# A change to a kernel

A Trainium2 kernel in raw Bass. Each change is traced through the code before it is run; then its result is given, and at the end why.

## The inputs

From the reference program:

~~~python
D_MODEL = 1024
BATCH = 1
SEQ = 256
DEPTH = 2
CHUNK = 64
POOL_WIDTH = D_MODEL // 4
POOL_WINDOWS = (2, 4, 8, 16)
POOL_GROUPS = len(POOL_WINDOWS)
POOL_GROUP_DIM = POOL_WIDTH // POOL_GROUPS
CONV_WIDTH = D_MODEL // 4
CONV_KERNEL = 31
ATTN_HEADS = 8
HEAD_DIM = 64
ATTN_WIDTH = ATTN_HEADS * HEAD_DIM
N_BRANCH = 3
Q_BLOCK = 128
D_FF = 2816
N_EXPERTS = 8
TOP_K = 2
D_FF_EXPERT = 3584
EPS = 1e-6
N_DENSE = (DEPTH + 1) // 2
N_MOE = DEPTH // 2
OFF_POOL = 0
OFF_CONV = OFF_POOL + POOL_WIDTH
OFF_Q = OFF_CONV + 2 * CONV_WIDTH
OFF_K = OFF_Q + ATTN_WIDTH
OFF_V = OFF_K + ATTN_WIDTH
OFF_F = OFF_V + ATTN_WIDTH
OFF_G = OFF_F + ATTN_HEADS
IN_COLS = OFF_G + N_BRANCH * D_MODEL
kernel_name = "hybrid_pool_conv_fox_moe_trunk"
_drawn_inputs = setup_inputs
def setup_inputs(seed: int = 0) -> dict:
    key = jax.random.key(seed)
    ks = jax.random.split(key, 32)
    L, D = DEPTH, D_MODEL
    nrm = lambda k, shape, fan_in: jax.random.normal(k, shape, jnp.float32) * (fan_in ** -0.5)
    gain = lambda k, shape: 1.0 + 0.05 * jax.random.normal(k, shape, jnp.float32)
    small = lambda k, shape: 0.02 * jax.random.normal(k, shape, jnp.float32)
    return {
        "x": jax.random.normal(ks[0], (BATCH, SEQ, D), jnp.float32),
        "g_mix": gain(ks[1], (L, D)),
        "w_in": nrm(ks[2], (L, D, IN_COLS), D),
        "b_gate": small(ks[3], (L, N_BRANCH * D)),
        "b_forget": jax.random.uniform(ks[4], (L, ATTN_HEADS), jnp.float32, 1.0, 6.0),
        "pool_w": nrm(ks[5], (L, POOL_GROUPS, POOL_GROUP_DIM, POOL_GROUP_DIM), POOL_GROUP_DIM),
        "pool_scale": gain(ks[6], (L, POOL_WIDTH)),
        "conv_w": nrm(ks[7], (L, CONV_KERNEL, CONV_WIDTH), CONV_KERNEL),
        "conv_b": small(ks[8], (L, CONV_WIDTH)),
        "conv_ln_g": gain(ks[9], (L, CONV_WIDTH)),
        "conv_ln_b": small(ks[10], (L, CONV_WIDTH)),
        "q_norm_g": gain(ks[11], (L, HEAD_DIM)),
        "k_norm_g": gain(ks[12], (L, HEAD_DIM)),
        "w_br_pool": nrm(ks[13], (L, POOL_WIDTH, D), POOL_WIDTH),
        "w_br_conv": nrm(ks[14], (L, CONV_WIDTH, D), CONV_WIDTH),
        "w_br_attn": nrm(ks[15], (L, ATTN_WIDTH, D), ATTN_WIDTH),
        "w_out": nrm(ks[16], (L, D, D), D),
        "g_ffn": gain(ks[17], (L, D)),
        "ffn_w1": nrm(ks[18], (N_DENSE, D, D_FF), D),
        "ffn_w3": nrm(ks[19], (N_DENSE, D, D_FF), D),
        "ffn_w2": nrm(ks[20], (N_DENSE, D_FF, D), D_FF),
        "router_w": nrm(ks[21], (N_MOE, D, N_EXPERTS), D),
        "exp_w1": nrm(ks[22], (N_MOE, N_EXPERTS, D, D_FF_EXPERT), D),
        "exp_w3": nrm(ks[23], (N_MOE, N_EXPERTS, D, D_FF_EXPERT), D),
        "exp_w2": nrm(ks[24], (N_MOE, N_EXPERTS, D_FF_EXPERT, D), D_FF_EXPERT),
    }
def setup_inputs(seed=0):
    import zlib
    import numpy as np
    out = dict(_drawn_inputs(seed))
    spreads = {}
    factors = {'b_gate': 2.678, 'conv_ln_b': 2.748, 'k_norm_g': 3.007}
    for name, (base, spread) in spreads.items():
        noise = np.random.default_rng([zlib.crc32(name.encode()), seed]).standard_normal(out[name].shape)
        drawn = base * np.exp(spread * noise) if base else spread * noise
        out[name] = __import__('jax').numpy.asarray(drawn.astype(out[name].dtype))
    for name, factor in factors.items():
        out[name] = (out[name] * factor).astype(out[name].dtype)
    return out
~~~

## The kernel

This version passes the check below. Parts that the changes do not touch are left out, as marked.

~~~python
from contextlib import ExitStack
import numpy as np
import concourse.bass as bass
from concourse import mybir
F32 = mybir.dt.float32
F32R = mybir.dt.float32r
I32 = mybir.dt.int32
U32 = mybir.dt.uint32
ALU = mybir.AluOpType
ACT = mybir.ActivationFunctionType
AX_X = mybir.AxisListType.X
P = 128
D = 1024
KC = D // P
S = 256
TT = S // P
DEPTH = 2
HEADS = 8
HD = 64
# ... lines 20 to 23 left out
OFF_POOL, OFF_CONV, OFF_Q, OFF_K, OFF_V, OFF_F, OFF_G = 0, 256, 768, 1280, 1792, 2304, 2312
D_FF = 2816
D_EXP = 3584
EXPERTS = 8
# ... lines 28 to 31 left out
PIECE = 2048
SLOT = PIECE + 8 * HEADS
C_IDENT, C_HALVES, C_UPTO, C_ONES, C_AFTER, C_BEFORE, C_MASK, C_IOTA, C_POOL = range(9)
N_CONST = C_POOL + 3 * len(WINDOWS)
A_GMIX, A_GFFN, A_BGATE, A_PSCALE, A_CONVW, A_CONVB, A_LNG, A_LNB, A_QG, A_KG, A_BF = (
    0, 8, 16, 40, 42, 104, 106, 108, 110, 111, 112)
# ... lines 38 to 44 stand in the diff
DENSE_PIECES = 3 * DENSE_BLOCKS
EXP_BLOCKS = D_EXP // 512
JOB_PIECES = 6 * EXP_BLOCKS
WIDE = 3
BASE = [0, MIX_PIECES + DENSE_PIECES]
DENSE0 = MIX_PIECES
MOE0 = BASE[1] + MIX_PIECES
UNITS = 37
ACT_UNITS = [0, 1, 3, 8] + list(range(9, 21))
DVE_UNITS = [2, 4, 5, 6, 7] + list(range(21, 37))
UNIT_PIECE = list(range(21)) + [21] * 4 + [22] * 4 + [23] * 2 + [24] * 2 + list(range(25, 29))
UNIT_BANK = [0, 1, 2, 4, 5, 0, 1, 2, 4] + [u % 3 for u in range(9, 21)] + [0, 1, 4, 5, 2, 0, 1, 4, 5, 2, 0, 1] + [0, 1, 2, 1]
UNIT_BEFORE = [max((v for v in range(u) if UNIT_BANK[v] == UNIT_BANK[u]), default=None) for u in range(UNITS)]
UNIT_LAST = [u + 1 == UNITS or UNIT_PIECE[u + 1] != UNIT_PIECE[u] for u in range(UNITS)]
PARTS = UNIT_LAST.count(False)
PAIRS = EXPERTS // 2
WRITTEN = PAIRS - 1
# ... lines 62 to 70 stand in the diff
TAPS_AHEAD = {12: 2, 13: 3, 14: 2, 15: 3, 16: 3, 17: 2}
HIGH_ORDER = {0: 1, 4: 2, 5: 3, 6: 4, 2: 5, 7: 6}
LOW_ORDER = {0: 1, 4: 2, 5: 3, 6: 4, 2: 5, 7: 6}
# ... lines 74 to 85 left out
def trunk(nc, xt, consts, params, w_in, w_br_pool, w_br_conv, w_br_attn, w_out,
          ffn_w1, ffn_w3, ffn_w2, exp_w1, exp_w3, exp_w2, out):
    with ExitStack() as ctx:
        def sb(name, shape, dt=F32):
            return ctx.enter_context(nc.sbuf_tensor(name, shape, dt))
        def sem(name):
            return ctx.enter_context(nc.semaphore(name))
        bank = [ctx.enter_context(nc.psum_tensor(f"bank{i}", [P, 512], F32)) for i in range(8)]
# ... lines 94 to 96 left out
        wh = [sb(f"w_high{i}", [P, SLOT], F32R) for i in range(RING)]
        xT = sb("xT", [P, KC, S])
        hf = sb("h_full", [P, KC, S])
# ... lines 100 to 107 stand in the diff
        hgH = sb("hg_high", [P, KC, 2 * P], F32R)
        hgL = sb("hg_low", [P, KC, 2 * P], F32R)
        sb("fill_h", [P, 48])
        cst = sb("cst", [P, N_CONST, P])
        par = sb("par", [P, DEPTH, N_PARAM])
        rt = sb("rt", [P, 512])
        rinv = sb("rinv", [P, 512])
# ... lines 115 to 121 stand in the diff
            fg = mb("fg", [P, 6, TT * HEADS])
            negmax = mb("negmax", [P, 2, 2])
            psum_ = mb("prob_sum", [P, 2, 2])
            pinv = mb("prob_inv", [P, 2, 2])
            half = mb("half_bias", [P, 24])
            yH = mb("y_high", [P, 8, S], F32R)
            yL = mb("y_low", [P, 8, S], F32R)
# ... lines 129 to 143 left out
        xgf = gate[:, 0:8, :]
# ... lines 145 to 162 left out
        htH = sb("ht_high", [P, TT, D], F32R)
        htL = sb("ht_low", [P, TT, D], F32R)
# ... lines 165 to 168 left out
        ysH = sb("ys_high", [P, D], F32R)
        ysL = sb("ys_low", [P, D], F32R)
# ... lines 171 to 177 stand in the diff
        wt = sb("wt", [P, 4, TT])
        pick = sb("pick", [P, 2, TT, 8])
        tmp8 = sb("tmp8", [P, TT, 8])
        cnt = sb("cnt", [P, 6, 8])
        over = sb("over", [P, EXTRA_JOBS, 8])
        jobs = sb("jobs", [P, 3, TT, 14])
        jobf = sb("jobf", [P, 16])
# ... lines 185 to 187 left out
        names = """const_in gains_in second_in first_high first_low second_high second_low high_done split_done used
            squares square_sums norm_stats norm_root norm_h h_high_done h_low_done norm_step norm_row norm_col xg_high xg_low xg_full
            f_soft nlf_zero rows_zero nlf_in consts_r head_rows bias_sum bias_high bias_low unit_part ln_taps unit_used_act unit_used_dve
# ... lines 191 to 199 stand in the diff
        first_in = [sem(f"first_in{m}") for m in range(3)]
        x_in = [sem(f"x_in{m}") for m in range(4)]
        raw_in = [sem(f"raw_in{i}") for i in range(RING)]
        def C(i, n=1):
            return cst[:, i:i + n, :].rearrange("p a b -> p (a b)")
        def A(l, i, n=1):
            return par[:, l, i:i + n]
        ident = C(C_IDENT)
        def fold(ap, k):
            return ap.rearrange("p (k n) -> p k n", k=k)
# ... lines 210 to 229 left out
        def split_high(act, c, r=0):
            act.wait_ge(raw_in[c % RING], r * 16 + 16 * (c // RING + 1))
            nc.scalar.activation(slot(wh, c), slot(raw, c), ACT.Copy).then_inc(s["high_done"], 1)
# ... lines 233 to 239 left out
        def products(pe, dst, terms, start=True, stop=True):
            for i, (lh, ll, rh, rl) in enumerate(terms):
                pe.matmul(dst, lh, rh, start=start and i == 0, stop=False)
                pe.matmul(dst, lh, rl, start=False, stop=False)
                last = pe.matmul(dst, ll, rh, start=False, stop=stop and i == len(terms) - 1)
            return last
# ... lines 246 to 320 left out
        def _(pool):
# ... lines 322 to 328 left out
            for l in range(DEPTH):
# ... lines 330 to 333 left out
                for m in range(4):
                    pool.wait_ge(s["unit_used_dve"], len(DVE_UNITS) * l + DVE_UNITS.index(25 + m) + 1)
                    dst = hf[:, 2 * m:2 * m + 2, :]
# ... lines 337 to 342 left out
            for i, (name, count) in enumerate((("m_ptout", 1), ("m_yhigh", 2), ("m_ylow", 2), ("m_comb", 4), ("m_add", 4))):
                nc.gpsimd.memset(none_yet[:, i:i + 1], 0.0).then_inc(s[name], count)
        @block.scalar
        def _(act):
            def root_table():
                nc.scalar.activation(warm, warm, ACT.Sqrt)
            def squares(nn, m):
                x_ready(act, nn, m)
                nc.scalar.activation(hf[:, 2 * m:2 * m + 2, :], xT[:, 2 * m:2 * m + 2, :],
                                     ACT.Square).then_inc(s["squares"], 1)
            def x_scaled(nn, m):
                x_ready(act, nn, m)
                for k in (2 * m, 2 * m + 1):
# ... lines 356 to 373 stand in the diff
                                     scale=1.0 / D).then_inc(s["norm_root"], 1)
                for c in ahead:
                    split_high(act, c)
                for g in range(4):
                    if nn == 0 and g == 2:
                        split_high(act, 3)
                    act.wait_ge(s["norm_h"], 8 * nn + 2 * g + 2)
                    nc.scalar.activation(hH[:, 2 * g:2 * g + 2, :], hf[:, 2 * g:2 * g + 2, :],
                                         ACT.Copy).then_inc(s["h_high_done"], 1)
            def mixer(l):
# ... lines 384 to 402 left out
                def merged_high(m):
                    act.wait_ge(s["merged"], 4 * l + m + 1)
                    nc.scalar.activation(hH[:, 2 * m:2 * m + 2, :], hf[:, 2 * m:2 * m + 2, :], ACT.Copy,
                                         scale=0.5).then_inc(s["merged_high"], 1)
                for n in range(3, MIX_PIECES):
# ... lines 408 to 470 left out
                    if n == 6:
                        unit_ready(act, l, 3)
                        nc.scalar.activation(cs[:].rearrange("p c t -> p (c t)"), bank[UNIT_BANK[3]][:], ACT.Tanh,
                                             scale=0.5).then_inc(s["unit_used_act"], 1)
                    if 8 <= n <= 11:
# ... lines 476 to 480 left out
                        nc.scalar.activation(rt[:], bank[6 + u % 2][:], ACT.Sqrt,
                                             bias=A(0, A_EPS64 if q else A_EPS),
                                             scale=1.0 if q else 1.0 / HD).then_inc(s["qk_root"], 1)
# ... lines 484 to 496 left out
                if l == 0:
                    for m in range(4):
                        x_scaled(1, m)
                        if m < 3:
                            split_high(act, DENSE0 + m)
                    root_table()
# ... lines 503 to 513 stand in the diff
                    if first:
                        act.wait_ge(s["d_scaled"], 2)
# ... lines 516 to 520 left out
                    nc.scalar.activation(gH2 if last else gH[:], gu[:], ACT.Copy).then_inc(s["d_high"], 1)
# ... lines 522 to 541 left out
            def experts():
                act.wait_ge(s["norm_stats"], 4)
                for t in range(TT):
                    ins = nc.scalar.activation(root2[:, t:t + 1], bank[(3, 6)[t]][:, 0:1], ACT.Sqrt, bias=A(0, A_EPS),
# ... lines 546 to 571 stand in the diff
                        nc.scalar.activation(ysH[:, 512 * h:512 * h + 512], bank[2 + h][:],
                                             ACT.Copy).then_inc(s["m_yhigh"], 1)
                def t_high(count, a):
                    act.wait_ge(s["m_t"], count)
                    nc.scalar.activation(geH[:, 512 * a:512 * a + 512], bank[TURN_BANKS[a]][:], ACT.Copy).then_inc(s["m_high"], 1)
# ... lines 577 to 586 stand in the diff
                    first = isinstance(j, int) and j == 0
                    if not first:
# ... lines 589 to 595 stand in the diff
                        for k in range(2):
                            split_high(act, c + k, r0)
                        if i == WIDE - 1:
                            act.wait_ge(s["m_permt"], j + 1)
                            nc.scalar.activation(permT[:], bank[4][:, 0:S], ACT.Copy).then_inc(s["m_ptout"], 1)
# ... lines 601 to 636 left out
            for m in range(4):
                x_scaled(0, m)
                act.wait_ge(first_in[m] if m < 3 else raw_in[0], 16)
                at = slice(m * (PIECE // 4), m * (PIECE // 4) + PIECE // 4)
# ... lines 641 to 643 left out
            nc.scalar.activation(wh[1][:, 0:SLOT // 2], raw[1][:, 0:SLOT // 2], ACT.Copy).then_inc(s["second_high"], 1)
            act.wait_ge(raw_in[1], 16)
            nc.scalar.activation(wh[1][:, SLOT // 2:], raw[1][:, SLOT // 2:], ACT.Copy).then_inc(s["high_done"], 1)
# ... lines 647 to 651 left out
        def _(dve):
            steps = [0]
            def step(ins):
                ins.then_inc(s["dve_step"], 1)
# ... lines 656 to 665 stand in the diff
                dve.wait_ge(s["norm_step"], nn + 1)
                def low(g):
                    dve.wait_ge(s["h_high_done"], 4 * nn + g + 1)
                    nc.vector.tensor_tensor(hL[:, 2 * g:2 * g + 2, :], hf[:, 2 * g:2 * g + 2, :],
                                            hH[:, 2 * g:2 * g + 2, :].bitcast(F32),
                                            ALU.subtract).then_inc(s["h_low_done"], 1)
# ... lines 672 to 680 left out
            def x_scaled_low(nn, m):
                dve.wait_ge(s["xg_high"], 4 * nn + m + 1)
                for k in (2 * m, 2 * m + 1):
                    ins = nc.vector.scalar_tensor_tensor(
                        out=yL[:, k, :], in0=xT[:, k, :], scalar=A(nn // 2, (A_GMIX, A_GFFN)[nn % 2] + k),
                        in1=yH[:, k, :].bitcast(F32), op0=ALU.mult, op1=ALU.subtract)
                ins.then_inc(s["xg_low"], 1)
            def mixer(l):
# ... lines 689 to 755 left out
                for n in range(3, MIX_PIECES):
# ... lines 757 to 846 left out
                    if n == 9:
                        dve.wait_ge(s["act_step"], 2 * l + 2)
                        dve.wait_ge(s["nlf_zero"], l + 1)
                        for at in (0, 32):
                            nc.vector.tensor_tensor(nlf[:, :, at:at + 8], fg[:, 3, :].rearrange("p (t h) -> p t h", t=TT),
                                                    fg[:, 4, :].rearrange("p (t h) -> p t h", t=TT),
                                                    ALU.subtract).then_inc(s["nlf_in"], 1)
                        nc.vector.tensor_tensor(sel8[:], ident[:, 0:8], ident[:, 32:40],
                                                ALU.add).then_inc(s["head_rows"], 1)
                    if n == 12:
                        dve.wait_ge(s["bias_high"], l + 1)
                        nc.vector.tensor_tensor(crow[32:64, :], bank[6][32:64, 0:384], crow[32:64, :].bitcast(F32),
                                                ALU.subtract).then_inc(s["bias_low"], 1)
                    run_taps(TAPS_AT.get(n, 0))
                for m in range(4):
                    if l == 0 and m == 2:
                        nc.vector.memset(zero[:].bitcast(F32), 0.0).then_inc(s["zeros"], 1)
# ... lines 864 to 872 stand in the diff
                def block_steps(par_, before, last=False, first=False):
                    if last:
                        dve.wait_ge(s["d_low"], before)
                    if first:
                        both = rinv[:, 0:S].unsqueeze(1).to_broadcast([P, 2, S])
                        dve.wait_ge(s["used"], DENSE0 + 2)
                        for m, b in enumerate((0, 2)):
                            at = slice(m * S, m * S + S)
                            nc.vector.tensor_tensor(sl[:, at], bank[b][:, at], rinv[:, 0:S], ALU.mult).then_inc(s["d_scaled"], 1)
# ... lines 882 to 921 left out
            def ht_low(f):
                t, half_ = GROUPS[f]
                cols = slice(512 * half_, 512 * half_ + 512)
                dve.wait_ge(s["ht_high"], f + 1)
                nc.vector.scalar_tensor_tensor(out=htL[:, t, cols], in0=bank[XG_BANKS[f]][:], scalar=rtok[:, t:t + 1],
# ... lines 927 to 969 stand in the diff
                stepped()
                step(nc.vector.reciprocal(wt[:, 3, :], wt[:, 2, :]))
                stepped()
# ... lines 973 to 981 left out
            def extra_columns(q):
                for k in range(EXTRA_JOBS):
                    step(nc.vector.tensor_tensor(tmp8[:], jobs[:, q, :, 0:8],
                                                 over[:, k, :].unsqueeze(1).to_broadcast([P, TT, 8]), ALU.mult))
                    stepped()
                    step(nc.vector.tensor_reduce(jobs[:, q, :, 8 + k:9 + k], tmp8[:], AX_X, ALU.add))
# ... lines 988 to 994 stand in the diff
                step(nc.vector.tensor_tensor(cnt[:, 2, :], cnt[:, 1, :], cnt[:, 4, :], ALU.mult))
                stepped()
                step(nc.vector.max(cnt[:, 3, :], cnt[:, 2, :]))
                step(nc.vector.tensor_reduce(cnt[:, 5, 0:1], cnt[:, 1, :], AX_X, ALU.add))
                stepped()
                for k in range(EXTRA_JOBS):
# ... lines 1001 to 1010 stand in the diff
                stepped()
                step(nc.vector.tensor_tensor(jobf[:, 12:13], cnt[:, 5, 1:2], cnt[:, 5, 2:3], ALU.add))
                step(nc.vector.scalar_tensor_tensor(out=jobf[:, 13:14], in0=cnt[:, 5, 1:2], scalar=-1.0, in1=cnt[:, 5, 2:3],
                                                    op0=ALU.add, op1=ALU.add))
                step(nc.vector.tensor_scalar(jobf[:, 8:8 + EXTRA_JOBS], jobf[:, 8:8 + EXTRA_JOBS], float(EXPERTS - 1), None, ALU.min))
                stepped()
# ... lines 1017 to 1024 stand in the diff
                nc.vector.scalar_tensor_tensor(out=dst, in0=bank[COMBINE_BANKS[q]][:], scalar=gcol[:, q // 2:q // 2 + 1],
# ... lines 1026 to 1032 stand in the diff
                    dve.wait_ge(s["m_silu"], count)
                    nc.vector.tensor_tensor(guE[:, 512 * a:512 * a + 512], slE[:, 512 * a:512 * a + 512], bank[(1, 6)[a]][:],
                                            ALU.mult).then_inc(s["m_mult"], 1)
                def t_low(count, a):
                    dve.wait_ge(s["m_high"], count)
                    ge = slice(512 * a, 512 * a + 512)
                    nc.vector.tensor_tensor(geL[:, ge], bank[TURN_BANKS[a]][:], geH[:, ge].bitcast(F32),
                                            ALU.subtract).then_inc(s["m_low"], 1)
# ... lines 1041 to 1046 left out
                def job(j, p, b):
                    r0, c = j * EXP_BLOCKS, MOE0
                    first = isinstance(j, int) and j == 0
# ... lines 1050 to 1061 left out
                    for i in range(WIDE):
# ... lines 1063 to 1076 left out
                        for a in range(2):
                            mult(r0 + (2 * i + 2 + a), j * JOB_PIECES + (c + 8), a)
                        if i:
# ... lines 1080 to 1093 stand in the diff
                    t_low(r0 + 2 * WIDE, 0)
                    split_low(dve, c + 2, r0)
                    t_low(r0 + 2 * WIDE + 1, 1)
# ... lines 1097 to 1112 left out
            for m in range(4):
# ... lines 1114 to 1116 left out
                at = slice(m * (PIECE // 4), m * (PIECE // 4) + PIECE // 4)
                nc.vector.tensor_tensor(wl[0][:, at], raw[0][:, at], wh[0][:, at].bitcast(F32),
                                        ALU.subtract).then_inc(s["first_low"] if m < 3 else s["split_done"], 1)
            for at, high, low in ((slice(0, SLOT // 2), (s["second_high"], 1), "second_low"),
                                  (slice(SLOT // 2, SLOT), (s["high_done"], 2), "split_done")):
                dve.wait_ge(*high)
# ... lines 1123 to 1129 stand in the diff
        def _(pe):
            def keep_awake(count, b, lhs, rhs):
                for i in range(count):
                    pe.matmul(bank[b][:], lhs, rhs, start=True, stop=True)
            def norm_stats(nn):
                pe.wait_ge(s["square_sums"], 3 * nn)
# ... lines 1136 to 1146 stand in the diff
                    who, name = (ACT_UNITS, "unit_used_act") if v in ACT_UNITS else (DVE_UNITS, "unit_used_dve")
                    pe.wait_ge(s[name], len(who) * l + who.index(v) + 1)
            def channel_unit(l, u, H, L, act_h, act_l, columns, between=None, rows_ready=None):
                bank_free(l, u)
                K = H.shape[1]
                for m in range(2):
# ... lines 1153 to 1155 left out
                    for k in range(K):
                        if rows_ready and m == 0 and k % 2 == 0:
                            rows_ready(k)
                        ins = products(pe, bank[UNIT_BANK[u]][:, m * S:m * S + S], [
# ... lines 1160 to 1173 stand in the diff
                    for t in range(TT):
                        ins = pe.matmul(bank[(3, 6)[t]][:, 0:1], hf[:, k, t * P:t * P + P], ones[:, 0:1],
                                        start=k == 0, stop=k == KC - 1)
                return ins
            def turn_group(src, b, f, name):
                t, half_ = GROUPS[f]
                for k in range(4):
# ... lines 1181 to 1189 stand in the diff
                    turn_group(xgf, XG_BANKS[f], f, "xg_turned")
            def mixer(l):
                b = BASE[l]
                def values_first():
                    H, L = fold(slot(wh, b), KC), fold(slot(wl, b), KC)
                    dst = [value_bank(P_V, t)[:, 0:256] for t in range(TT)]
                    def part(t, ks):
                        for k in ks:
                            if k % 2 == 0:
                                pe.wait_ge(s["xg_low"], 8 * l + k // 2 + 1)
                            at = slice(t * P, t * P + P)
# ... lines 1201 to 1409 left out
            def dense():
                def up(c, r, b, H_in=hH, L_in=hL, ahead=False):
                    H, L = take_piece(pe, c, r)
                    for ks in ((range(6), range(6, KC)) if ahead else (range(KC),)):
# ... lines 1414 to 1419 left out
                        for m in range(2):
                            for k in ks:
# ... lines 1422 to 1425 left out
                                at = (1 - m if c == DENSE0 + 1 else m) * S
# ... lines 1427 to 1451 left out
                with pe.Fori(1, (DENSE_BLOCKS - 1) // 2) as i:
                    pair(i)
# ... lines 1454 to 1483 stand in the diff
                        pe.wait_ge(s["m_gout"], p * 8 + (n - 3))
                    for k in range(2):
                        ch = 2 * g + k
                        for t in range(TT):
                            ins = pe.matmul(bank[b][:, 2 * k * P:2 * k * P + 2 * P], (htL if low else htH)[:, t, ch * P:ch * P + P],
                                            perm[:, t, :], start=t == 0, stop=t == TT - 1)
                    ins.then_inc(s["m_gather"], 1)
# ... lines 1491 to 1496 stand in the diff
                            f = slice(512 * a, 512 * a + 512)
                            ins = products(pe, bank[b][:], [
# ... lines 1499 to 1503 left out
                def turn(count, a):
                    pe.wait_ge(s["m_mult"], count + a)
# ... lines 1506 to 1523 left out
                def combine():
                    for q, b in enumerate(COMBINE_BANKS):
                        for y in (ysH, ysL):
# ... lines 1527 to 1552 stand in the diff
                        pe.wait_ge(s["x_copied"], 4)
                    else:
# ... lines 1555 to 1651 left out
        lo, at = HD * (g % 2), A_POOLW + P * (g // 2) + HD * (g % 2)
# ... lines 1653 to 1673 left out
~~~

## The check

Each version is built for the chip and then run in the instruction-level simulator with its race detector on. The run must end, and the outputs must be finite and agree with the reference within bounds. A version can fail by a data race, a semaphore race, a deadlock, NaN or inf, wrong values, a read of memory that it has not written, or a refusal by the build. The simulator fills memory that was never written with NaN and refuses most reads of bytes that still belong to an earlier tile.

## Change 1, to the kernel above

~~~diff
--- before.py
+++ after.py
@@ -38,7 +38,6 @@
 A_EPS, A_EPS64, A_POOLW, A_ROUTER = 120, 121, 122, 378
 N_PARAM = A_ROUTER + KC * 8 - 8 + P
 SMALL = 2 * KC * 8 - 8 + P
-ROUTER = KC * 8 - 8 + P
 P_V, P_CONV, P_Q, P_K, P_POOL, P_GATE, P_BRPOOL, P_BRCONV, P_BRATTN, P_OUT = 0, 2, 4, 6, 8, 9, 21, 22, 23, 25
 MIX_PIECES = 29
 DENSE_BLOCKS = D_FF // S
@@ -62,9 +61,9 @@
 PAIRS_MAX = (EXPERTS + EXTRA_JOBS + 1) // 2
 GATHER_PARTS = ((0, 0), (0, 1), (1, 0), (1, 1), (0, 2), (0, 3), (1, 2), (1, 3))
 GATHER_BANKS = (0, 5, 6, 1)
-GATHER_FIRST = (0, 5, 6, 7)
+GATHER_FIRST = (5, 7, 4, 0, 5, 7, 4, 1)
 COMBINE_BANKS = (5, 4, 6, 7)
-XG_BANKS, X_BANKS = (4, 0, 1, 2), (3, 6, 4, 3)
+XG_BANKS, X_BANKS = (4, 0, 1, 2), (3, 6, 2, 7)
 GROUPS = ((0, 0), (1, 0), (0, 1), (1, 1))
 TURN_BANKS = (4, 7)
 TAPS_AT = {6: 6, 7: 6, 8: 1, 9: 1, 10: 2, 11: 2, 12: 6, 13: 5, 14: 5, 15: 4, 16: 5, 17: 4}
@@ -100,8 +99,11 @@
         with ExitStack() as normed:
             def nb(name, shape, dt=F32R):
                 return normed.enter_context(nc.sbuf_tensor(name, shape, dt))
-            wfH = nb("wf_high", [P, SMALL])
-            wfL = nb("wf_low", [P, SMALL])
+            wg = nb("router_gain", [P, KC, EXPERTS], F32)
+            uptor = nb("upto_r", [P, P])
+            onesr = nb("ones_r", [P, P])
+            selr = nb("sel_r", [P, TT, EXPERTS])
+            nb("fill_r", [P, 2 * SMALL - KC * EXPERTS - 2 * P - TT * EXPERTS], F32)
             hH = nb("h_high", [P, KC, S])
             hL = nb("h_low", [P, KC, S])
         sb("fill_wf", [P, 2 * SMALL - 48])
@@ -115,7 +117,6 @@
         ones = sb("ones", [P, P])
         misc = sb("misc", [P, 8])
         warm, root2, rtok = misc[:, 0:1], misc[:, 2:4], misc[:, 4:6]
-        f8 = rinv[0:8, S:2 * S]
         with ExitStack() as mix:
             def mb(name, shape, dt=F32):
                 return mix.enter_context(nc.sbuf_tensor(name, shape, dt))
@@ -171,7 +172,7 @@
         permC = sb("perm_copy", [P, TT, P])
         permT = sb("perm_t", [P, S], F32R)
         perm = sb("perm", [P, TT, 2 * P], F32R)
-        lg = sb("lg", [P, TT, 8])
+        iota1 = sb("iota_one", [P, P])
         top = sb("top", [P, TT, 8])
         topi = sb("topi", [P, TT, 8], U32)
         topf = sb("topf", [P, TT, 8])
@@ -191,9 +192,9 @@
             qk_sq qk_stats qk_root pool_in_ready pooled_ready pool_lin
             y_full y_high_done y_low_done ln_mean ln_zc ln_sq ln_var ln_root ln_v ln_th
             scores max_done exp_done prob_done prob_t prob_t_out pv values_copied two_merged merged merged_high merged_low
-            dve_step act_step wf_high wf_low zeros par_in tables ones_set f_raw f_copied d_y
+            dve_step act_step small_set router_set zeros par_in tables ones_set d_y
             d_scaled d_silu d_mult d_high d_low d_res
-            r_logits r_lg r_exp r_pick r_rank x_turned x_copied xg_turned ht_high ht_low
+            r_logits r_lg r_exp r_pick r_rank r_count x_turned x_copied xg_turned ht_high ht_low
             m_silu m_mult m_t m_high m_low m_yhigh m_ylow m_left m_gather m_gout m_perm m_permc m_permt m_ptout
             m_comb m_add jobs_ready stored""".split()
         s = {n: sem(n) for n in names}
@@ -356,18 +357,18 @@
                     ins = nc.scalar.activation(yH[:, k, :], xT[:, k, :], ACT.Copy,
                                                scale=A(nn // 2, (A_GMIX, A_GFFN)[nn % 2] + k))
                 ins.then_inc(s["xg_high"], 1)
-                if nn % 2 == 0:
-                    return
-                squares(nn, m)
                 if nn == 1:
-                    return
+                    squares(nn, m)
+            def x_for_rows(m):
+                squares(3, m)
                 for k in (2 * m, 2 * m + 1):
                     ins = nc.scalar.activation(xgf[:, k, :], xT[:, k, :], ACT.Copy, scale=A(1, A_GFFN + k))
                 ins.then_inc(s["xg_full"], 1)
             def small_params(l):
-                nc.scalar.activation(half[:], A(l, A_BGATE, 24), ACT.Copy, scale=0.5).then_inc(s["wf_high"], 1)
+                nc.scalar.activation(half[:], A(l, A_BGATE, 24), ACT.Copy, scale=0.5).then_inc(s["small_set"], 1)
                 if l:
-                    nc.scalar.activation(wfH[:, 0:ROUTER], A(l, A_ROUTER, ROUTER), ACT.Copy).then_inc(s["wf_high"], 1)
+                    nc.scalar.activation(uptor[:], C(C_UPTO), ACT.Copy).then_inc(s["small_set"], 1)
+                    nc.scalar.activation(onesr[:], C(C_ONES), ACT.Copy).then_inc(s["small_set"], 1)
             def norm(nn, ahead=()):
                 act.wait_ge(s["norm_stats"], nn + 1)
                 nc.scalar.activation(rt[:, 0:S], bank[3][:, 0:S], ACT.Sqrt, bias=A(0, A_EPS),
@@ -503,11 +504,12 @@
                     split_high(act, DENSE0 + 3)
                 else:
                     for m in range(4):
-                        x_scaled(3, m)
+                        x_for_rows(m)
                         if m < 3:
                             split_high(act, MOE0 + m)
                         if m == 2:
                             root_table()
+                            split_high(act, MOE0 + 3)
             def dense():
                 norm(1)
                 def block_steps(par_, before, last=False, first=False):
@@ -546,26 +548,22 @@
                                                scale=1.0 / D)
                 ins.then_inc(s["norm_root"], 1)
                 act.wait_ge(s["norm_step"], 4)
-                for f, (t, half_) in enumerate(GROUPS):
+                def ht_out(f):
+                    t, half_ = GROUPS[f]
                     act.wait_ge(s["xg_turned"], f + 1)
                     nc.scalar.activation(htH[:, t, 512 * half_:512 * half_ + 512], bank[XG_BANKS[f]][:], ACT.Copy,
                                          scale=rtok[:, t:t + 1]).then_inc(s["ht_high"], 1)
-                act.wait_ge(s["r_lg"], 1)
-                nc.scalar.activation(wt[:, 1, :], wt[:, 0, :], ACT.Exp).then_inc(s["r_exp"], 1)
                 def x_out(f):
                     t, half_ = GROUPS[f]
                     act.wait_ge(s["x_turned"], f + 1)
                     nc.scalar.activation(xacc[:, t, 512 * half_:512 * half_ + 512], bank[X_BANKS[f]][:],
                                          ACT.Copy).then_inc(s["x_copied"], 1)
-                x_out(0)
-                x_out(1)
-                def gathers_out(ns, p, first=GATHER_BANKS):
+                def gathers_out(ns, p, banks=GATHER_BANKS * 2):
                     for n in ns:
                         low, g = GATHER_PARTS[n]
                         act.wait_ge(s["m_gather"], p * 8 + (n + 1))
                         dst = (hgL if low else hgH)[:, 2 * g:2 * g + 2, :]
-                        b = first[n] if n < 4 else GATHER_BANKS[n - 4]
-                        nc.scalar.activation(dst, fold(bank[b][:], 2), ACT.Copy).then_inc(s["m_gout"], 1)
+                        nc.scalar.activation(dst, fold(bank[banks[n]][:], 2), ACT.Copy).then_inc(s["m_gout"], 1)
                 def y_out(j):
                     for h in range(2):
                         act.wait_ge(*((s["used"], j * JOB_PIECES + MOE0) if h else (s["m_left"], j)))
@@ -577,10 +575,17 @@
                 def silu(up_done, a):
                     act.wait_ge(s["used"], up_done)
                     nc.scalar.activation(slE[:, 512 * a:512 * a + 512], bank[(0, 5)[a]][:], ACT.Silu).then_inc(s["m_silu"], 1)
-                gathers_out(range(4), 0, GATHER_FIRST)
-                x_out(2)
-                x_out(3)
-                gathers_out(range(4, 8), 0)
+                ht_out(0)
+                ht_out(1)
+                gathers_out(range(2), 0, GATHER_FIRST)
+                ht_out(2)
+                gathers_out(range(2, 4), 0, GATHER_FIRST)
+                ht_out(3)
+                gathers_out(range(4, 8), 0, GATHER_FIRST)
+                for f in range(4):
+                    x_out(f)
+                act.wait_ge(s["r_lg"], 1)
+                nc.scalar.activation(wt[:, 1, :], wt[:, 0, :], ACT.Exp).then_inc(s["r_exp"], 1)
                 nc.scalar.activation(root2[:, 0:1], warm, ACT.Silu)
                 def job(j, p, b):
                     r0, c = j * EXP_BLOCKS, MOE0
@@ -589,7 +594,7 @@
                         for k in range(3):
                             split_high(act, c + k, r0)
                         y_out(j)
-                    split_high(act, c + 3, r0)
+                        split_high(act, c + 3, r0)
                     silu(j * JOB_PIECES + (MOE0 + 2), 0)
                     c += 4
                     for i in range(WIDE):
@@ -656,10 +661,12 @@
                 steps[0] += 1
             def stepped():
                 dve.wait_ge(s["dve_step"], steps[0])
-            def small_low(l):
-                dve.wait_ge(s["wf_high"], 3)
-                nc.vector.tensor_tensor(wfL[:, 0:ROUTER], A(l, A_ROUTER, ROUTER), wfH[:, 0:ROUTER].bitcast(F32),
-                                        ALU.subtract).then_inc(s["wf_low"], 1)
+            def router_gains():
+                dve.wait_ge(s["par_in"], 32)
+                nc.vector.tensor_tensor(wg[:], A(1, A_ROUTER, KC * EXPERTS).rearrange("p (k e) -> p k e", k=KC),
+                                        A(1, A_GFFN, KC).unsqueeze(2).to_broadcast([P, KC, EXPERTS]),
+                                        ALU.mult).then_inc(s["router_set"], 1)
+                step(nc.vector.tensor_scalar(iota1[:], C(C_IOTA), 1.0, None, ALU.add))
             def norm(nn):
                 dve.wait_ge(s["norm_root"], nn + 1)
                 nc.vector.reciprocal(rinv[:, 0:S], rt[:, 0:S]).then_inc(s["norm_step"], 1)
@@ -864,9 +871,13 @@
                     residual(33 + m)
                     if m in (1, 2):
                         split_low(dve, (MOE0 if l else DENSE0) + m - 1)
-                    x_scaled_low(2 * l + 1, m)
-                    if m == 3:
+                    if l == 0:
+                        x_scaled_low(1, m)
+                    if m == 2 + (l == 0):
                         split_low(dve, (MOE0 if l else DENSE0) + 2)
+                    if l and m == 2:
+                        step(nc.vector.memset(jobs[:], 0.0))
+                        step(nc.vector.memset(jobf[:], 0.0))
                 dve.wait_ge(s["unit_used_dve"], len(DVE_UNITS) * (l + 1))
             def dense():
                 norm(1)
@@ -927,43 +938,38 @@
                                                in1=htH[:, t, cols].bitcast(F32), op0=ALU.mult,
                                                op1=ALU.subtract).then_inc(s["ht_low"], 1)
             def route():
-                iota8 = C(C_IOTA)[:, 0:8]
-                step(nc.vector.memset(jobs[:], 0.0))
-                step(nc.vector.memset(jobf[:], 0.0))
-                dve.wait_ge(s["f_raw"], 1)
-                nc.vector.tensor_copy(f8, bank[7][0:8, S:2 * S]).then_inc(s["f_copied"], 1)
-                dve.wait_ge(s["norm_root"], 4)
-                nc.vector.reciprocal(rtok, root2).then_inc(s["norm_step"], 1)
-                dve.wait_ge(s["norm_step"], 4)
                 dve.wait_ge(s["r_logits"], 1)
                 for t in range(TT):
-                    step(nc.vector.tensor_scalar(lg[:, t, :], bank[7][:, 8 * t:8 * t + 8], rtok[:, t:t + 1], None, ALU.mult))
+                    step(nc.vector.max(top[:, t, :], bank[7][:, 8 * t:8 * t + 8]))
                 stepped()
                 for t in range(TT):
-                    step(nc.vector.max(top[:, t, :], lg[:, t, :]))
-                stepped()
-                for t in range(TT):
-                    step(nc.vector.max_index(topi[:, t, :], top[:, t, :], lg[:, t, :]))
-                nc.vector.tensor_tensor(wt[:, 0, :], top[:, :, 1], top[:, :, 0], ALU.subtract).then_inc(s["r_lg"], 1)
+                    step(nc.vector.max_index(topi[:, t, :], top[:, t, :], bank[7][:, 8 * t:8 * t + 8]))
                 stepped()
                 step(nc.vector.tensor_copy(topf[:], topi[:]))
                 stepped()
-                for t in range(TT):
-                    for a in range(2):
-                        step(nc.vector.tensor_scalar(pick[:, a, t, :], iota8, topf[:, t, a:a + 1], None, ALU.is_equal))
+                step(nc.vector.tensor_tensor(pick[:], C(C_IOTA)[:, 0:8].unsqueeze(1).unsqueeze(1).to_broadcast([P, 2, TT, 8]),
+                                             topf[:, :, 0:2].rearrange("p t a -> p a t").unsqueeze(3).to_broadcast([P, 2, TT, 8]),
+                                             ALU.is_equal))
                 stepped()
-                sel = jobs[:, 0, :, 0:8]
-                nc.vector.tensor_tensor(sel, pick[:, 0], pick[:, 1], ALU.add).then_inc(s["r_pick"], 1)
-                ht_low(0)
-                ht_low(1)
+                nc.vector.tensor_tensor(selr[:], pick[:, 0], pick[:, 1], ALU.add).then_inc(s["r_pick"], 1)
+                dve.wait_ge(s["norm_root"], 4)
+                nc.vector.reciprocal(rtok, root2).then_inc(s["norm_step"], 1)
+                step(nc.vector.tensor_tensor(wt[:, 0, :], top[:, :, 1], top[:, :, 0], ALU.subtract))
+                dve.wait_ge(s["r_pick"], 1)
                 dve.wait_ge(s["r_rank"], 1)
-                nc.vector.tensor_copy(jobs[:, 1, :, 0:8], bank[7][:, 32:48].rearrange("p (t e) -> p t e", t=TT)).then_inc(s["tables"], 1)
-                step(nc.vector.tensor_copy(cnt[:, 0, :], bank[7][:, 64:72]))
-                dve.wait_ge(s["tables"], 1)
-                for b in range(2):
-                    make_perm(perm[:, :, b * P:b * P + P], b, "m_perm")
-                ht_low(2)
-                ht_low(3)
+                step(nc.vector.tensor_tensor(jobs[:, 1, :, 0:8], bank[7][:, 32:48].rearrange("p (t e) -> p t e", t=TT),
+                                             selr[:].bitcast(F32), ALU.mult))
+                stepped()
+                nc.vector.tensor_tensor(perm[:].rearrange("p t (b n) -> p t b n", b=2),
+                                        iota1[:].unsqueeze(1).unsqueeze(1).to_broadcast([P, TT, 2, P]),
+                                        jobs[:, 1, :, 0:2].unsqueeze(3).to_broadcast([P, TT, 2, P]),
+                                        ALU.is_equal).then_inc(s["m_perm"], 4)
+                dve.wait_ge(s["r_count"], 1)
+                nc.vector.tensor_copy(cnt[:, 0, :], bank[7][:, 64:72]).then_inc(s["tables"], 1)
+                dve.wait_ge(s["norm_step"], 4)
+                for f in range(4):
+                    ht_low(f)
+                nc.vector.tensor_tensor(wt[:, 0, :], wt[:, 0, :], rtok, ALU.mult).then_inc(s["r_lg"], 1)
             def job_weights():
                 dve.wait_ge(s["r_exp"], 1)
                 step(nc.vector.tensor_scalar(wt[:, 2, :], wt[:, 1, :], 1.0, None, ALU.add))
@@ -988,7 +994,7 @@
                     stepped()
             def job_counts():
                 iota8 = C(C_IOTA)[:, 0:8]
-                stepped()
+                dve.wait_ge(s["tables"], 1)
                 step(nc.vector.tensor_scalar(cnt[:, 1, :], cnt[:, 0, :], P + 0.5, None, ALU.is_gt))
                 step(nc.vector.tensor_scalar(cnt[:, 4, :], iota8, -1.0, 16.0, ALU.mult, ALU.add))
                 stepped()
@@ -1001,10 +1007,11 @@
                     step(nc.vector.scalar_tensor_tensor(out=over[:, k, :], in0=cnt[:, 2, :], scalar=cnt[:, 3, k:k + 1],
                                                         in1=cnt[:, 1, :], op0=ALU.is_equal, op1=ALU.mult))
                 stepped()
-                for q in range(2):
-                    extra_columns(q)
+            def extra_ranks():
+                extra_columns(1)
                 step(nc.vector.tensor_scalar(jobs[:, 1, :, 8:8 + EXTRA_JOBS], jobs[:, 1, :, 8:8 + EXTRA_JOBS], -float(P), None, ALU.add))
-                step(nc.vector.tensor_copy(jobf[:, 0:8], iota8))
+            def job_table():
+                step(nc.vector.tensor_copy(jobf[:, 0:8], C(C_IOTA)[:, 0:8]))
                 step(nc.vector.tensor_scalar(jobf[:, 8:8 + EXTRA_JOBS], cnt[:, 3, 0:EXTRA_JOBS], -1.0, 16.0, ALU.mult, ALU.add))
                 step(nc.vector.tensor_scalar(cnt[:, 5, 1:2], cnt[:, 5, 0:1], 0.5, float(PAIRS), ALU.is_gt, ALU.add))
                 step(nc.vector.tensor_scalar(cnt[:, 5, 2:3], cnt[:, 5, 0:1], 2.5, None, ALU.is_gt))
@@ -1017,8 +1024,8 @@
                 nc.vector.tensor_copy(jobi[:], jobf[:]).then_inc(s["jobs_ready"], 1)
             def make_perm(dst, j, name):
                 for t in range(TT):
-                    nc.vector.tensor_scalar(dst[:, t, :], C(C_IOTA), jobs[:, 1, t, bass.ds(j, 1)], jobs[:, 0, t, bass.ds(j, 1)],
-                                            ALU.is_equal, ALU.mult).then_inc(s[name], 1)
+                    nc.vector.tensor_scalar(dst[:, t, :], iota1[:], jobs[:, 1, t, bass.ds(j, 1)], None,
+                                            ALU.is_equal).then_inc(s[name], 1)
             def add_rows(count, q, at=None):
                 dve.wait_ge(s["m_comb"], count + (q if at is None else at) + 1)
                 dst = xacc[:, q // 2, 512 * (q % 2):512 * (q % 2) + 512]
@@ -1026,7 +1033,6 @@
                                                in1=dst, op0=ALU.mult, op1=ALU.add).then_inc(s["m_add"], 1)
             def experts():
                 route()
-                job_counts()
                 stepped()
                 def mult(count, up_done, a):
                     dve.wait_ge(s["used"], up_done)
@@ -1080,14 +1086,15 @@
                             split_low(dve, c + 10, r0)
                         if first and i == 0:
                             job_weights()
+                        if isinstance(j, int) and i == 0 and 1 <= j <= 4:
+                            (job_counts, extra_ranks, lambda: extra_columns(2), job_table)[j - 1]()
+                            stepped()
                         if i == 1:
                             make_perm(perm[:, :, b * P:b * P + P], j + 2, "m_perm")
                             make_perm(permC, j, "m_permc")
                             nc.vector.tensor_copy(gcol[:].unsqueeze(2), jobs[:, 2, :, bass.ds(j, 1)])
                         if i:
                             split_low(dve, c + 11, r0)
-                        if first and i == 1:
-                            extra_columns(2)
                         c += 12 if i else 10
                     split_low(dve, c, r0)
                     split_low(dve, c + 1, r0)
@@ -1123,7 +1130,7 @@
                 nc.vector.tensor_tensor(wl[1][:, at], raw[1][:, at], wh[1][:, at].bitcast(F32), ALU.subtract).then_inc(s[low], 1)
             for l in range(DEPTH):
                 if l:
-                    small_low(l)
+                    router_gains()
                 mixer(l)
                 dense() if l == 0 else experts()
         @block.tensor
@@ -1136,11 +1143,6 @@
                 for k in range(2):
                     ins = pe.matmul(bank[3][:, 0:S], ones[:], hf[:, k, :], start=k == 0, stop=k == 1)
                 ins.then_inc(s["norm_stats"], 1)
-            def small_turn(b, at, count, name):
-                pe.wait_ge(s["f_copied"], count)
-                for t in range(TT):
-                    ins = pe.transpose(bank[b][:, at + 8 * t:at + 8 * t + 8], f8[:, t * P:t * P + P], C(C_IDENT)[0:8, 0:8])
-                ins.then_inc(s[name], 1)
             def bank_free(l, u):
                 v = UNIT_BEFORE[u]
                 if v is not None:
@@ -1160,14 +1162,15 @@
                             (H[:, k, c0:c0 + P], L[:, k, c0:c0 + P], act_h[:, k, :], act_l[:, k, :])],
                             start=k == 0, stop=k == K - 1)
                 ins.then_inc(s["used" if UNIT_LAST[u] else "unit_part"], 1)
-            def logits(k):
-                if k == 0:
-                    pe.wait_ge(s["wf_low"], 1)
-                if k % 2 == 0:
-                    pe.wait_ge(s["xg_low"], 12 + k // 2 + 1)
-                at = 8 * k
-                return products(pe, bank[7][:, S:2 * S], [
-                    (wfH[:, at:at + P], wfL[:, at:at + P], yH[:, k, :], yL[:, k, :])], start=k == 0, stop=k == KC - 1)
+            def logits(m):
+                if m == 0:
+                    pe.wait_ge(s["router_set"], 1)
+                pe.wait_ge(s["unit_used_dve"], len(DVE_UNITS) + DVE_UNITS.index(33 + m) + 1)
+                for k in (2 * m, 2 * m + 1):
+                    for t in range(TT):
+                        ins = pe.matmul(bank[7][:, 8 * t:8 * t + 8], xT[:, k, t * P:t * P + P], wg[:, k, :],
+                                        start=k == 0 and t == 0, stop=k == KC - 1 and t == TT - 1)
+                return ins
             def token_sums(m):
                 pe.wait_ge(s["squares"], 12 + m + 1)
                 for k in (2 * m, 2 * m + 1):
@@ -1181,9 +1184,8 @@
                     ins = pe.transpose(bank[b][:, k * P:k * P + P], src[:, 4 * half_ + k, t * P:t * P + P], ident)
                 ins.then_inc(s[name], 1)
             def routing_ahead():
-                for k in range(4):
-                    logits(k)
                 for m in range(2):
+                    logits(m)
                     token_sums(m)
                 pe.wait_ge(s["xg_full"], 2)
                 for f in range(2):
@@ -1454,30 +1456,23 @@
                 down(DENSE0 + DENSE_PIECES - 1, 0, DENSE_BLOCKS, stop=True)
             def experts():
                 still = hH[:, 0, 0:P], hH[:, 0:2, :].rearrange("p a b -> p (a b)")
-                still = hH[:, 0, 0:P], hH[:, 0:2, :].rearrange("p a b -> p (a b)")
-                for k in range(4, 6):
-                    logits(k)
+                logits(2)
                 token_sums(2)
                 keep_awake(2, 5, *still)
+                logits(3).then_inc(s["r_logits"], 1)
                 token_sums(3).then_inc(s["norm_stats"], 1)
-                logits(6)
-                logits(7).then_inc(s["f_raw"], 1)
                 pe.wait_ge(s["xg_full"], 4)
-                turn_group(xgf, XG_BANKS[2], 2, "xg_turned")
-                small_turn(7, 0, 1, "r_logits")
-                turn_group(xgf, XG_BANKS[3], 3, "xg_turned")
-                keep_awake(6, 5, *still)
+                for f in range(2, 4):
+                    turn_group(xgf, XG_BANKS[f], f, "xg_turned")
+                pe.wait_ge(s["small_set"], 4)
                 pe.wait_ge(s["r_pick"], 1)
-                sel = [jobs[:, 0, t, 0:8] for t in range(TT)]
-                pe.matmul(bank[7][:, 32:40], C(C_BEFORE), sel[0], start=True, stop=True)
-                pe.matmul(bank[7][:, 40:48], C(C_ONES), sel[0], start=True, stop=False)
-                pe.matmul(bank[7][:, 40:48], C(C_BEFORE), sel[1], start=False, stop=True)
-                pe.matmul(bank[7][:, 64:72], C(C_ONES), sel[0], start=True, stop=False)
-                pe.matmul(bank[7][:, 64:72], C(C_ONES), sel[1], start=False, stop=True).then_inc(s["r_rank"], 1)
+                pe.matmul(bank[7][:, 32:48], uptor[:], selr[:].rearrange("p t e -> p (t e)"), start=True, stop=False)
+                pe.matmul(bank[7][:, 40:48], onesr[:], selr[:, 0, :], start=False, stop=True).then_inc(s["r_rank"], 1)
+                pe.matmul(bank[7][:, 64:72], onesr[:], selr[:, 0, :], start=True, stop=False)
+                pe.matmul(bank[7][:, 64:72], onesr[:], selr[:, 1, :], start=False, stop=True).then_inc(s["r_count"], 1)
                 pe.wait_ge(s["norm_root"], 4)
                 for f in range(2):
                     turn_group(xT, X_BANKS[f], f, "x_turned")
-                    keep_awake(1, 5, *still)
                 def gather(n, p, b):
                     low, g = GATHER_PARTS[n]
                     if n >= 4:
@@ -1491,6 +1486,8 @@
                 def up(c, r, banks, kn, side, gathered=None):
                     for k0 in range(0, KC, kn):
                         if gathered is not None and k0:
+                            if isinstance(gathered, int) and gathered == 8:
+                                first_rows()
                             pe.wait_ge(s["m_gout"], gathered)
                         H, L = take_piece(pe, c, r, kn)
                         for a, b in enumerate(banks):
@@ -1527,26 +1524,31 @@
                             ins = pe.matmul(bank[b][:], permT[:, (q // 2) * P:(q // 2) * P + P],
                                             y[:, 512 * (q % 2):512 * (q % 2) + 512], start=y is ysH, stop=y is ysL)
                         ins.then_inc(s["m_comb"], 1)
+                pe.wait_ge(s["ht_high"], 2)
+                pe.wait_ge(s["m_perm"], 4)
+                gather(0, 0, GATHER_FIRST[0])
+                pe.wait_ge(s["tables"], 1)
+                gather(1, 0, GATHER_FIRST[1])
+                pe.wait_ge(s["ht_low"], 2)
+                gather(2, 0, GATHER_FIRST[2])
+                gather(3, 0, GATHER_FIRST[3])
                 pe.wait_ge(s["ht_high"], 4)
-                pe.wait_ge(s["m_perm"], 4)
-                pe.wait_ge(s["ht_low"], 2)
-                for n in range(4):
-                    if n == 2:
-                        pe.wait_ge(s["x_copied"], 2)
-                    gather(n, 0, GATHER_FIRST[n])
-                for f in range(2, 4):
-                    turn_group(xT, X_BANKS[f], f, "x_turned")
-                for n in range(4, 8):
-                    if n == 6:
-                        pe.wait_ge(s["ht_low"], 4)
-                    gather(n, 0, GATHER_BANKS[n - 4])
+                gather(4, 0, GATHER_FIRST[4])
+                gather(5, 0, GATHER_FIRST[5])
+                def first_rows():
+                    pe.wait_ge(s["ht_low"], 4)
+                    gather(6, 0, GATHER_FIRST[6])
+                    gather(7, 0, GATHER_FIRST[7])
+                    pe.wait_ge(s["m_gout"], 6)
+                    for f in range(2, 4):
+                        turn_group(xT, X_BANKS[f], f, "x_turned")
                 def job(j, p, b):
                     r0, c = j * EXP_BLOCKS, MOE0
                     side = slice(b * P, b * P + P)
                     if b:
                         c = up(c, r0, (0,), 4, side)
                     else:
-                        pe.wait_ge(s["m_gout"], p * 8 + 5)
+                        pe.wait_ge(s["m_gout"], p * 8 + (4 if isinstance(j, int) and j == 0 else 5))
                         c = up(c, r0, (0,), 4, side, p * 8 + 8)
                     c = up(c, r0, (1,), 4, side)
                     if isinstance(j, int) and j == 0:
~~~

### Trace

1. The diff in order.
 - `ROUTER` is removed.
 - `GATHER_FIRST` becomes `(5, 7, 4, 0, 5, 7, 4, 1)` and `X_BANKS` becomes `(3, 6, 2, 7)`.
 - `wfH`/`wfL` are replaced by `wg`, `uptor`, `onesr`, `selr` and `fill_r`. `f8` is removed, and `lg` becomes `iota1`.
 - Semaphores `wf_high`, `wf_low`, `f_raw` and `f_copied` go. `small_set`, `router_set` and `r_count` come.
 - ACT: `x_for_rows`, `small_params`, an early `split_high(MOE0 + 3)`, and `ht_out`, the gathers, `x_out` and Exp reordered.
 - DVE: `router_gains`, `jobs`/`jobf` memsets moved into the mixer, `route` rewritten, the job table spread over jobs 1 to 4, and `make_perm` on `iota1`.
 - PE: fp32 `logits(m)`, rank and count matmuls in bank 7 with separate signals, new first gathers, and `first_rows` inside `up`.

2. Space of the normed scope. `SMALL` = 128 - 8 + 128 = 248, so the old pair took 496 floats. The new buffers take 64 + 128 + 128 + 16 = 336, and `fill_r` takes 160, again 496. `fill_wf` is 448 floats, so `hgH` starts at 448, inside `fill_r`. Gather outputs do not reach `selr` or `onesr`, and `hH` stays where it was.

3. Do `iota1` (written before mixer 1) and `jobs` (cleared at its m == 2) lie over live mixer buffers? Both are allocated after the `mix` scope. The buffers that fix the offsets are partly left out, so no overlap is shown and nothing rests on it.

4. Counts of `small_set`: layer 0 gives 1 and layer 1 gives 3, so `pe.wait_ge(s["small_set"], 4)` covers `uptor` and `onesr`. `wg` is written under `router_set`, awaited at m == 0.

5. Logits. PE reads `xT` chunks 2m and 2m+1 after `unit_used_dve` of unit 33+m, which for m = 0 is 20 + 16 + 1 = 37. Whether that increment sits on the write of `xT` is in left-out lines. Operands are `xT` [128 x 128] and `wg` [128 x 8], both F32, with output in bank 7. Only k = 0, t = 0 has `start`. Does t = 1 at k = 0 add to stale data? The first matmul clears the bits of the whole bank, so columns 8:16 are overwritten and later k accumulate. Correct.

6. Routing arithmetic. The gain is folded into `wg`, and the positive `rtok` scales both logits alike, so max and index need no scaling. The difference is multiplied by `rtok` before `r_lg`. Ranks are inclusive and multiplied by `selr`, and `iota1` starts at 1, so an unselected token (rank 0) matches nothing. Extra ranks become rank - 128, and unselected ones -128, again no match. Whether `C_UPTO` is inclusive in the needed direction is in the unseen host code.

7. Same-engine reads on DVE. `wt[:, 0, :]` is written by a `step`, and the following `stepped()` after the rank multiply covers it. `rtok` is guarded by `norm_step` 4, `selr` by `r_pick`, and `jobs[:, 1]` by `stepped()`. The Trainium skill's VectorE page says that the DRAIN does not make a same-engine read-after-write safe; the waits are present.

8. New operands. `pick` uses [P,2,TT,8] with zero steps. The perm write is [P,TT,2,P]. Each has three free dimensions at most, in SBUF. `max` and `max_index` read one PSUM tensor in bank 7, which is allowed.

9. Bank 7 around rank and count. PE issues
 `pe.matmul(bank[7][:, 32:48], ...)`, then
 `pe.matmul(bank[7][:, 40:48], ...).then_inc(s["r_rank"], 1)`, then two matmuls into `bank[7][:, 64:72]`, the last with `r_count`.
 DVE does `dve.wait_ge(s["r_rank"], 1)` and reads `bank[7][:, 32:48]` in the multiply with `selr`. Only later comes `dve.wait_ge(s["r_count"], 1)`. What orders that DVE read against the two count matmuls? PE waits on nothing between `r_rank` and them, and DVE waits only for `r_rank`. Nothing orders them in either direction.
 The columns are disjoint, 32:48 against 64:72, but the bank is the same and all four quadrants are touched. The Trainium skill's PSUM page says a TensorE write and a VectorE read on one bank and quadrant raise a collision even at disjoint columns, and asks for guards by bank. The old code put `r_rank` on the last of the five matmuls, so this pair was ordered. This is a bank conflict. `start=True` at 64:72 clears only bits, so the rank values would survive in a serial run.

10. Earlier bank 7 use. The rank matmuls wait `r_pick`, which follows `max_index` through `stepped()`, so logits reads are finished. Gather 1 writes bank 7 after `tables` 1, incremented by the count copy. Closed.

11. First gathers.
 - n = 0 in bank 5 follows `keep_awake` on the same engine.
 - n = 2 (bank 4) and n = 3 (bank 0) follow `ht_low` 2, the last readers of XG groups 0 and 1.
 - n = 4, 5 and 6 reuse banks 5, 7 and 4, guarded by `m_gout` 1, 2 and 3.
 - n = 7 in bank 1 and x group 2 in bank 2 follow `ht_low` 4.
 - x group 3 in bank 7 follows `m_gout` 6.
 - `up` in bank 0 waits `m_gout` 4, and bank 1 is used after `m_gout` 8.

12. Cycle check. ACT does `ht_out` 0 and 1, then waits `m_gather` 2, which needs `tables`. DVE gives `tables` before `ht_low(0)`. `ht_low` 2 frees gathers 2 and 3, and then ACT gives `ht_high` 4. Gathers 6 and 7 come from `first_rows` in `up(0)`, whose piece is split ahead. `x_out(2)` needs `first_rows`, which waits only `m_gout` 6. Exp follows, and it waits only for `r_lg`, which DVE gives at the end of `route`, before `job_weights`. No cycle in the printed lines.

13. Job table. The written jobs are 0 to 5, and counts, ranks, weights and table come at 1, 2, 3 and 4. Column 8 is first needed by `make_perm` at j = 6. In time.

14. Weighing. The fault met first is the bank 7 pair of step 9: the DVE rank read against the count matmuls, unordered on every schedule. Its visibility depends on the check treating bank conflicts as races. Other accesses close, apart from the hidden layout of step 3. The forecast is a data race through a PSUM bank conflict, with a pass possible if only bytes are compared.

Verdict before the run: it fails with a data race (chance of passing: 46 in 100).

### Result

The version failed with a data race.

~~~text
PsumBankConflict: PSUM bank conflict (core 0): DVE READ(bank7) and the earlier PE WRITE(bank7) both use PSUM bank 7, partitions 0-31, and nothing orders them: the earlier instruction is PE instruction #4644 and engine DVE is only synchronized with PE instructions through #4642.
Prior Instruction I-9847 :  PE Matmult out=[dt.float32@bank7_set+64:[[512, 128], [1, 8]]] in=[dt.float32r@sel_r_set+8:[[16, 128], [1, 8]], dt.float32r@ones_r_set:[[128, 128], [1, 128]]] start_tensor_calc=False stop_tensor_calc=True tile_size=(128, 128) tile_position=(0, 0)  update:S[r_count]++1
Current Instruction I-4207 : DVE TensorTensor wait:S[r_rank]>=1 out=[dt.float32@jobs_set+28:[[84, 128], [14, 2], [1, 8]]] in=[dt.float32@bank7_set+32:[[512, 128], [1, 16]], dt.float32@sel_r_set:[[16, 128], [1, 16]]] op=AluOpType.mult  update:S[dve_step]++1
~~~

## Trying a fix

Step 9 found it. PE #4644 is the `r_count` matmul into `bank7+64`. DVE is synchronized only through #4642, the `r_rank` matmul, when I-4207 reads `bank7+32`. The read must also wait for `r_count`, which follows `r_rank` on PE with no wait between.

~~~diff
--- before.py
+++ after.py
@@ -958,4 +958,5 @@
                 dve.wait_ge(s["r_pick"], 1)
                 dve.wait_ge(s["r_rank"], 1)
+                dve.wait_ge(s["r_count"], 1)
                 step(nc.vector.tensor_tensor(jobs[:, 1, :, 0:8], bank[7][:, 32:48].rearrange("p (t e) -> p t e", t=TT),
                                              selr[:].bitcast(F32), ALU.mult))
@@ -965,5 +966,4 @@
                                         jobs[:, 1, :, 0:2].unsqueeze(3).to_broadcast([P, TT, 2, P]),
                                         ALU.is_equal).then_inc(s["m_perm"], 4)
-                dve.wait_ge(s["r_count"], 1)
                 nc.vector.tensor_copy(cnt[:, 0, :], bank[7][:, 64:72]).then_inc(s["tables"], 1)
                 dve.wait_ge(s["norm_step"], 4)
~~~

Both DVE reads of bank 7 now follow the last count matmul, and the next PE write there, gather 1, waits for `tables`. Moving the wait adds no cycle, since PE needs nothing from DVE between `r_rank` and `r_count`, and no count or buffer changes. What remains is a later fault that the first one hid, in the new gathers, the spread job table or the unseen layout. A pass is more likely than not. Chance of passing: 77 in 100.

The patched version read memory that it had not written, or went out of bounds.

~~~text
RuntimeError: Attempt to read data for sbuf tensor iota_one (id: 82) accessed memory that's potentially conflicting with
  - bias_rows (line 122, 
~~~

### A second try, on top of the first

The first fault is gone: no bank conflict is reported, and a fault it hid now shows. The message, cut after `bias_rows (line 122, `, says a read of `iota_one` meets bytes that conflict with that buffer. `iota_one` is `iota1`, which change 1 puts where `lg` stood, after the `mix` scope. `router_gains` fills it before `mixer(l)` at l = 1. `bias_rows`, likely `crow` of that scope, is likely written inside that mixer over the same bytes, so the ranks read by the `perm` compare do not meet 1..128. This is what step 3 left open. The fill must follow mixer 1, as the first write of `lg` did. After `norm_root` 4 in `route`, ACT and PE are past the mixer, and DVE is about to wait for `r_rank` anyway. The `jobs` and `jobf` clears already follow unit 35.

~~~diff
--- before.py
+++ after.py
@@ -667,5 +667,4 @@
                                         A(1, A_GFFN, KC).unsqueeze(2).to_broadcast([P, KC, EXPERTS]),
                                         ALU.mult).then_inc(s["router_set"], 1)
-                step(nc.vector.tensor_scalar(iota1[:], C(C_IOTA), 1.0, None, ALU.add))
             def norm(nn):
                 dve.wait_ge(s["norm_root"], nn + 1)
@@ -956,4 +955,5 @@
                 nc.vector.reciprocal(rtok, root2).then_inc(s["norm_step"], 1)
                 step(nc.vector.tensor_tensor(wt[:, 0, :], top[:, :, 1], top[:, :, 0], ALU.subtract))
+                step(nc.vector.tensor_scalar(iota1[:], C(C_IOTA), 1.0, None, ALU.add))
                 dve.wait_ge(s["r_pick"], 1)
                 dve.wait_ge(s["r_rank"], 1)
~~~

The fill now comes after every mixer write of `bias_rows`, and the `stepped()` after the rank multiply covers it before the `perm` compare and every `make_perm`. It reads only `cst`, and the step total is unchanged. The remaining risk is that `jobs` or `jobf`, cleared inside the mixer, also lie over a buffer written later, or that a fault in the jobs themselves shows. Those buffers are not printed, so a pass is likely but open. Chance of passing: 75 in 100.

The patched version passed the check.

The run confirms that both faults are gone in the check; the version was not run on a chip. The patch cures both, each hunk by real order. It gives up the early release of the rank read, which now waits for both count matmuls, and the fill ahead of the mixer. That `crow` is `bias_rows` was a guess at left-out lines. That no mixer access of `bias_rows` comes after the new fill also rests partly on lines that are not printed.

## Why change 1 failed

The deciding rule, in both the message and the Trainium skill's PSUM page, is that two engines must be ordered per bank and quadrant, even at disjoint columns. Before the change, `r_rank` sat on the last of the five matmuls, so both DVE reads followed all of them.

The second rule is about space. A buffer allocated after a closed scope may share bytes with that scope's buffers, and where it does, its fill must follow every use of those bytes by them that comes before its own last read. Before the change `lg` was filled in `route`, behind the mixer.

A chip is exposed to the first fault too. The skill page reports a collision error and mostly wrong read data when such accesses overlap in time. Whether these short ones do overlap was not run.

The trace in hindsight. Step 9 decided the first fault, with the pair and the missing order.

Step 5 is false at "20 + 16 + 1 = 37": `DVE_UNITS` has 5 + 16 = 21 entries and unit 33 has index 17, so the wait is 21 + 17 + 1 = 39. Step 12 is false at "waits only `m_gout` 6": `first_rows` first waits for `ht_low` 4, and its gathers wait for `m_gout` 3 and 4.

Step 14's doubt whether the check reports bank conflicts is settled: it does. Its forecast of a possible pass if only bytes are compared did not hold, since the `iota_one` fault remained once the bank conflict was gone. Step 3 asked the right question and then rested nothing on it. The second run answers it for `iota1`: its early fill met a mixer buffer, and in the patched version the fill in `route` passes. The early clears of `jobs` and `jobf` stayed in the mixer and passed as well. Steps 5 and 6 also leaned on unseen lines.

To carry over. When a semaphore increment moves to an earlier matmul of a group, check every later matmul into the same PSUM bank against the reader that this increment releases, even at disjoint columns. When the fill of a buffer moves ahead of a phase, check that nothing in that phase still reads or writes the same bytes.
